# GpSimd setup of the hgrn2/conformer layer kernel: constants, masks, and an accumulating DMA into an SBUF buffer under its own semaphore

A Trainium2 kernel in raw Bass, reviewed for correctness before it was run.

## The reference

~~~python
import jax, jax.numpy as jnp
from jax import lax
import numpy as np
D_MODEL = 2048
BATCH = 1
SEQ = 512
DEPTH = 1
CHUNK = 64
W_A = D_MODEL // 2
W_B = D_MODEL // 2
D_MIX = W_A + W_B
H_A = 8
D_K = W_A // H_A
D_V = W_A // H_A
CONV_WIDTH = 31
N_IN = 4 * W_A + 3 * W_B
EPS = 1e-6
LB_FLOOR = 1e-30
kernel_name = "hgrn2_conformer_hybrid_trunk"
def rmsnorm(x, g):
    xf = x.astype(jnp.float32)
    y = xf * lax.rsqrt(jnp.mean(xf * xf, axis=-1, keepdims=True) + EPS)
    return (y * g.astype(jnp.float32)).astype(x.dtype)
def layernorm(x, g, b):
    xf = x.astype(jnp.float32)
    mu = jnp.mean(xf, axis=-1, keepdims=True)
    var = jnp.mean(jnp.square(xf - mu), axis=-1, keepdims=True)
    y = (xf - mu) * lax.rsqrt(var + EPS)
    return (y * g.astype(jnp.float32) + b.astype(jnp.float32)).astype(x.dtype)
def layer_lower_bounds(lb_logits):
    p = jax.nn.softmax(lb_logits.astype(jnp.float32), axis=0)
    return jnp.cumsum(p, axis=0) - p[0:1]
def hgrn2_mixer(q, fz, iv, lb, norm_g):
    B, T, _ = q.shape
    nc = T // CHUNK
    def heads(u, d):
        return u.astype(jnp.float32).reshape(B, nc, CHUNK, H_A, d).transpose(1, 0, 3, 2, 4)
    lb_h = lb.astype(jnp.float32).reshape(H_A, 1, D_K)
    zq = heads(q, D_K) * (D_K ** -0.5)
    zf = heads(fz, D_K)
    v = heads(iv, D_V)
    log_lb = jnp.log(jnp.maximum(lb_h, LB_FLOOR))
    log_f = jnp.logaddexp(log_lb, jnp.log1p(-lb_h) + jax.nn.log_sigmoid(zf))
    k = (1.0 - lb_h) * jax.nn.sigmoid(-zf)
    causal = jnp.tril(jnp.ones((CHUNK, CHUNK), dtype=bool))[:, :, None]
    def step(S, inp):
        qc, kc, vc, gc = inp
        b = jnp.cumsum(gc, axis=-2)
        diff = b[..., :, None, :] - b[..., None, :, :]
        decay = jnp.where(causal, jnp.exp(jnp.where(causal, diff, 0.0)), 0.0)
        scores = jnp.einsum('bhtk,bhtsk,bhsk->bhts', qc, decay, kc)
        o = jnp.einsum('bhts,bhsv->bhtv', scores, vc) \
            + jnp.einsum('bhtk,bhkv->bhtv', qc * jnp.exp(b), S)
        b_last = b[..., -1:, :]
        S_new = jnp.exp(b_last[..., 0, :])[..., None] * S \
            + jnp.einsum('bhsk,bhsv->bhkv', kc * jnp.exp(b_last - b), vc)
        return S_new, o
    S0 = jnp.zeros((B, H_A, D_K, D_V), jnp.float32)
    _, o = lax.scan(step, S0, (zq, k, v, log_f))
    o = o.transpose(1, 0, 3, 2, 4).reshape(B, T, H_A, D_V)
    o = o * lax.rsqrt(jnp.mean(o * o, axis=-1, keepdims=True) + EPS) * norm_g.astype(jnp.float32)
    return o.reshape(B, T, W_A).astype(q.dtype)
def conformer_conv(u, ug, dw_k, dw_b, ln_g, ln_b):
    a = u * jax.nn.sigmoid(ug)
    y = lax.conv_general_dilated(
        a, dw_k.astype(a.dtype)[:, None, :],
        window_strides=(1,), padding=[(CONV_WIDTH - 1, 0)],
        dimension_numbers=('NWC', 'WIO', 'NWC'), feature_group_count=W_B)
    y = y + dw_b.astype(y.dtype)
    y = layernorm(y, ln_g, ln_b)
    return jax.nn.silu(y)
def setup_inputs(seed: int = 0) -> dict:
    key = jax.random.key(seed)
    ks = jax.random.split(key, 12)
    f32 = jnp.float32
    x = jax.random.normal(ks[0], (BATCH, SEQ, D_MODEL), f32)
    pre_norm_g = 1.0 + 0.05 * jax.random.normal(ks[1], (DEPTH, D_MODEL), f32)
    post_norm_g = 1.0 + 0.05 * jax.random.normal(ks[2], (DEPTH, D_MODEL), f32)
    w_in = jax.random.normal(ks[3], (DEPTH, D_MODEL, N_IN), f32) * D_MODEL ** -0.5
    lb_logits = 0.5 * jax.random.normal(ks[4], (DEPTH, W_A), f32)
    hg_norm_g = 1.0 + 0.05 * jax.random.normal(ks[5], (DEPTH, D_V), f32)
    dw_kernel = jax.random.normal(ks[6], (DEPTH, CONV_WIDTH, W_B), f32) * CONV_WIDTH ** -0.5
    dw_bias = 0.02 * jax.random.normal(ks[7], (DEPTH, W_B), f32)
    conv_ln_g = 1.0 + 0.05 * jax.random.normal(ks[8], (DEPTH, W_B), f32)
    conv_ln_b = 0.02 * jax.random.normal(ks[9], (DEPTH, W_B), f32)
    w_out = jax.random.normal(ks[10], (DEPTH, D_MIX, D_MODEL), f32) * D_MIX ** -0.5
    return {"x": x, "pre_norm_g": pre_norm_g, "post_norm_g": post_norm_g, "w_in": w_in,
            "lb_logits": lb_logits, "hg_norm_g": hg_norm_g, "dw_kernel": dw_kernel,
            "dw_bias": dw_bias, "conv_ln_g": conv_ln_g, "conv_ln_b": conv_ln_b, "w_out": w_out}
def reference(x, pre_norm_g, post_norm_g, w_in, lb_logits, hg_norm_g, dw_kernel,
              dw_bias, conv_ln_g, conv_ln_b, w_out):
    lower_bounds = layer_lower_bounds(lb_logits)
    split_pts = [W_A, 2 * W_A, 3 * W_A, 4 * W_A, 4 * W_A + W_B, 4 * W_A + 2 * W_B]
    for l in range(DEPTH):
        h = rmsnorm(x, pre_norm_g[l])
        proj = jnp.einsum('btd,dn->btn', h, w_in[l].astype(h.dtype))
        q, fz, iv, gate_a, u, ug, gate_b = jnp.split(proj, split_pts, axis=-1)
        o_a = hgrn2_mixer(q, fz, iv, lower_bounds[l], hg_norm_g[l]) * jax.nn.silu(gate_a)
        o_b = conformer_conv(u, ug, dw_kernel[l], dw_bias[l], conv_ln_g[l], conv_ln_b[l]) \
            * jax.nn.silu(gate_b)
        mixed = jnp.concatenate([o_a, o_b], axis=-1)
        y = jnp.einsum('btm,md->btd', mixed, w_out[l].astype(mixed.dtype))
        x = x + rmsnorm(y, post_norm_g[l])
    return x
_drawn_inputs = setup_inputs
def setup_inputs(seed=0):
    import zlib
    import numpy as np
    out = dict(_drawn_inputs(seed))
    spreads = {}
    factors = {'dw_bias': 3.836, 'conv_ln_g': 2.777, 'conv_ln_b': 7.651}
    for name, (base, spread) in spreads.items():
        noise = np.random.default_rng([zlib.crc32(name.encode()), seed]).standard_normal(out[name].shape)
        drawn = base * np.exp(spread * noise) if base else spread * noise
        out[name] = __import__('jax').numpy.asarray(drawn.astype(out[name].dtype))
    for name, factor in factors.items():
        out[name] = (out[name] * factor).astype(out[name].dtype)
    return out
~~~

## The kernel before

This version passed the check below.

Parts that the change does not touch are left out, as marked.

~~~python
from contextlib import ExitStack
import concourse.bass as bass
from concourse import mybir
def build_layer(nc, x, pre_norm_g, post_norm_g, w_in, lb_logits, hg_norm_g, dw_kernel, dw_bias,
                conv_ln_g, conv_ln_b, w_out, out):
    fp32, fp32r, i8 = mybir.dt.float32, mybir.dt.float32r, mybir.dt.int8
    ALU, ACT, AX = mybir.AluOpType, mybir.ActivationFunctionType, mybir.AxisListType
    ds = bass.ds
    P = 128
    _, T, D = x.shape
    W_A = lb_logits.shape[1]
    W_B = dw_bias.shape[1]
    TAPS = dw_kernel.shape[1]
    H = W_A // P
    J = W_B // P
    KT = D // P
    HK = KT // 2
    TT = T // P
    UW = HK * P
    RING = 4
    EPS, LB_FLOOR = 1e-6, 1e-30
    Q_SCALE = float(P) ** -0.5
    LN2_50 = 34.657359027997264
    WARM = 20
    FIRST = (0, 2, 1, 3)
    AHEAD = 2
    CONV_T, HEAD_T = 3, 4
    CONV_U, HEAD_U = 2 * CONV_T, 2 * HEAD_T
    N_HEAD = J * CONV_U
    N_OUT = N_HEAD + H * HEAD_U
    CHUNKS = D // 512
    OUT_U = (W_A + W_B) // (2 * P)
    N_END = N_OUT + CHUNKS * OUT_U
    COL_Q, COL_F, COL_V, COL_GA = 0, W_A, 2 * W_A, 3 * W_A
    COL_U, COL_UG, COL_GB = 4 * W_A, 4 * W_A + W_B, 4 * W_A + 2 * W_B
    CONV_COLS = (COL_UG, COL_U)
    HEAD_COLS = (COL_F, COL_Q, COL_GB, COL_GA)
    VH = 4
    VW = VH * P
    VK = UW // VW
    GROUPS_V = J // VH
    LEVELS = {0: 64, 1: 32, 4: 4}
    MID_K, MID_Q = 2, 3
    WHOLE = 2
    RUN, GROUP = 8, 32
    GROUPS = P // GROUP
    MID_W = [GROUP - RUN * (i + 1) for i in range(3)]
    MID_AT = [GROUPS * sum(MID_W[:i]) for i in range(4)]
    MID = MID_AT[3]
    NEAR = 3 * P // 2
    NEAR_COPIES = 4
    MID_COPIES = 6
    COPIES = NEAR_COPIES + WHOLE + MID_COPIES + 1
    FOUR_MASK, TWO_MASK, NEAR_MASK = MID, MID + P // 2, MID + P
    HALF = T // 2
    PAIRS = [0, 1, 2] + [H // 2 + q for q in range(J // 2)] + [3]
    MIX_AT = [2 * q + r for q in PAIRS for r in range(2)]
    ctx = ExitStack()
    with ctx:
        def sb(name, shape, dt=fp32):
            return ctx.enter_context(nc.sbuf_tensor(name, shape, dt))
        def sems(names):
            return [ctx.enter_context(nc.semaphore(n)) for n in names.split()]
        h_hi = sb("h_hi", [P, KT * T], fp32r)
        h_lo = sb("h_lo", [P, KT * T], fp32r)
        w_raw = sb("w_raw", [P, RING * UW])
        w_hi = sb("w_hi", [P, RING * UW], fp32r)
        w_lo = sb("w_lo", [P, RING * UW], fp32r)
        mix = sb("mix", [P, KT * T])
        gates = sb("gates", [P, J * T])
        work = sb("work", [P, 20 * T + HALF])
        def part(n, k=1):
            return work[:, n * T:(n + k) * T]
        t1, t2, t3, t4 = (part(n) for n in range(4))
        bcum, key, qry, kmod = (part(n) for n in range(4, 8))
        lev = [part(8), part(9), part(10), work[:, 11 * T:12 * T + HALF], work[:, 12 * T + HALF:13 * T + HALF]]
        kdec, qdec, vals, probs, sgate, lnr, state = (
            work[:, n * T + HALF:(n + 1) * T + HALF] for n in range(13, 20))
        SQ_U = 6
        sq_slot = (SQ_U + 3) % RING
        sq_hi = w_hi[:, sq_slot * UW:sq_slot * UW + T]
        sq_lo = w_hi[:, sq_slot * UW + T:sq_slot * UW + 2 * T]
        PADW = TAPS - 1 + T
        apad = [work[:, 10 * T + r * PADW:10 * T + (r + 1) * PADW] for r in range(2)]
        glu = kdec
        grow = work[0:KT, 0:P]
        gcol = work[:, T:T + KT]
        stage = work[:, 4 * T:4 * T + 3 * P]
        ident = sb("ident", [P, P])
        ones = sb("ones", [P, P])
        ones_r = sb("ones_r", [P, P], fp32r)
        near = sb("near", [P, 3 * HALF])[:, :]
        near_even, near_odd, near_two = (near[:, n * HALF:(n + 1) * HALF] for n in range(3))
        mask = sb("mask", [P, NEAR_MASK + P], i8)
        NPAR = TAPS + 4
        par = sb("par", [P, NPAR * J + 1])
        par3 = par[:, 0:NPAR * J].rearrange("p (n j) -> p n j", j=J)
        HGC = NPAR * J
        tap = sb("tap", [P, 2 * (TAPS + 1)])
        lnp = sb("lnp", [P, 2])
        lbw = sb("lbw", [P, 4 * H])
        lbp = sb("lbp", [P, 3 * H])
        hcur = sb("hcur", [P, 3])
        ebl = sb("ebl", [P, TT])
        ssq = sb("ssq", [P, TT * CHUNKS])
        rst = sb("rst", [P, 2 * TT])
        epsb = sb("epsb", [P, 1])
        EPSB = epsb[:, 0:1]
        near_mask = mask[:, NEAR_MASK:]
        banks = ctx.enter_context(nc.psum_tensor("banks", [P, 8 * 512], fp32))
        def bank(n, k=1):
            return banks[:, n * 512:(n + k) * 512]
        def x_pair(th, k):
            return bank(2 + (k // 2) % 6)[:, (k % 2) * 2 * P:(k % 2 + 1) * 2 * P]
        def h_pair(h, th, k):
            return h[:, k * T + th * 2 * P:k * T + (th + 1) * 2 * P]
        LV0, LV1, XB, OB = bank(4), bank(5), bank(6), bank(7)
        (gain_in, par_in, res_in, stored) = sems("gain_in par_in res_in stored")
        x_in = sems("x_in0a x_in0b x_in1a x_in1b x_in2 x_in3")
        raw_in = sems("raw_in0 raw_in1 raw_in2 raw_in3")
        (hi_done, lo_done, unit_done) = sems("hi_done lo_done unit_done")
        (pool_c, ident_ready, masks_ready, par_t, par_ready, lb_v, lb_s) = sems(
            "pool_c ident_ready masks_ready par_t par_ready lb_v lb_s")
        (gain_t, gain_col, eps_ready, x_ss, x_rst, x_scaled, x_tr, x_hi, x_lo, x_sq, x_ln) = sems(
            "gain_t gain_col eps_ready x_ss x_rst x_scaled x_tr x_hi x_lo x_sq x_ln")
        (ug_s, ug_taken, glu_ready, u_taken, gb_taken, tap_ready, tap_done, ysum_done) = sems(
            "ug_s ug_taken glu_ready u_taken gb_taken tap_ready tap_done ysum_done")
        (mean_done, cen_done, csq_done, vacc_done, var_done, lnr_s) = sems(
            "mean_done cen_done csq_done vacc_done var_done lnr_s")
        (ln_x, ln_v, ln_s, ln_sig) = sems("ln_x ln_v ln_s ln_sig")
        (gate_taken, gate_s, gate_ls, gate_sig, gate_ready) = sems(
            "gate_taken gate_s gate_ls gate_sig gate_ready")
        (hc_ready, f_s, f_v, f_la, key_ready, q_taken, v_taken) = sems(
            "hc_ready f_s f_v f_la key_ready q_taken v_taken")
        (lev_d, lev_e, lev_ready, kdec_e, kdec_ready, qdec_e, qdec_ready, ebl_ready) = sems(
            "lev_d lev_e lev_ready kdec_e kdec_ready qdec_e qdec_ready ebl_ready")
        (lev_done, vals_ready, kt_done, kt_taken, probs_done) = sems(
            "lev_done vals_ready kt_done kt_taken probs_done")
        (st_done, st_v, o_done, osq_done, osq_hi, norm_done, rs_s, on_done, head_done) = sems(
            "st_done st_v o_done osq_done osq_hi norm_done rs_s on_done head_done")
        (mhi_done, mlo_done, y_mm, y_taken, y_sq, y_ssum, y_rs, y_out) = sems(
            "mhi_done mlo_done y_mm y_taken y_sq y_ssum y_rs y_out")
        block = ctx.enter_context(nc.Block())
        def cut(t, m, odd):
            return t.rearrange("p (g two m) -> p g two m", two=2, m=m)[:, :, odd, :]
        def mid(t, i, blocks=TT):
            t = t.rearrange("p (c x) -> p c x", c=blocks)[:, :, MID_AT[i]:MID_AT[i + 1]]
            return t.rearrange("p c (g w) -> p c g w", g=GROUPS)
        def after(t, i, blocks=TT):
            return t.rearrange("p (c g x) -> p c g x", c=blocks, g=GROUPS)[:, :, :, RUN * (i + 1):]
        def runs(t, m):
            return t.rearrange("p (g m) -> p g m", m=m)
        def every_block(m, blocks=TT):
            return m.rearrange("p (one t) -> p one t", one=1).broadcast_to([P, blocks, m.shape[1]])
        def out_parts(tt):
            w = 512 if tt == TT - 1 else D
            return [(a, a + w) for a in range(0, D, w)]
        def run_pairs(m):
            return [(2 * m * r, m * r) for r in range(P // (2 * m))]
        def x_tr_count(th, k):
            return k // 4 + 1 if th == 0 else KT // 4 + k // 4 + 1
        def held(eng, value):
            return value if isinstance(value, int) else eng.to_reg(value)
        @block.sync
        def _(sp):
            def load_unit(n, slot, src, width):
                sp.dma_start(w_raw[:, slot * UW:(slot + 1) * UW].rearrange("p (k c) -> p k c", c=width),
                             src.rearrange("(k p) c -> p k c", p=P)).then_inc(raw_in[slot], 16)
            def in_unit(n, slot, half, col):
                load_unit(n, slot, w_in[0, half * UW:(half + 1) * UW, ds(col, P)], P)
            def first_loads():
                for at, n in enumerate(FIRST):
                    in_unit(n, n, n % 2, CONV_COLS[n // 2])
                    if at >= 2:
                        x_load(at)
                par_loads()
            def conv_loads(j):
                for s in range(CONV_U):
                    n = CONV_U * j + s
                    if n < RING:
                        continue
                    sp.wait_ge(raw_in[n % RING], 16 * (n // RING))
                    sp.wait_ge(lo_done, FIRST.index(n - RING) + 1 if n < 2 * RING else n - RING + 1)
                    if s < 4:
                        in_unit(n, n % RING, s % 2, CONV_COLS[s // 2] + j * P)
                    else:
                        k = VK * (2 * (j % VH) + s - 4)
                        load_unit(n, n % RING, w_in[0, k * P:(k + VK) * P, ds(COL_V + j // VH * VW, VW)], VW)
            def x_load(tt):
                if tt < 2:
                    for half in range(2):
                        a, b = half * UW, (half + 1) * UW
                        sp.dma_start(mix[:, tt * D + a:tt * D + b], x[0, tt * P:(tt + 1) * P, a:b]).then_inc(x_in[2 * tt + half], 16)
                else:
                    sp.dma_start(mix[:, tt * D:(tt + 1) * D], x[0, tt * P:(tt + 1) * P, :]).then_inc(x_in[2 + tt], 16)
            def par_loads():
                dwr = dw_kernel[0].rearrange("w (j c) -> (w j) c", c=P)
                R1 = TAPS * J - P
                sp.dma_start(stage[:, 0:P], dwr[0:P, :]).then_inc(par_in, 16)
                sp.dma_start(stage[0:R1, P:2 * P], dwr[P:TAPS * J, :]).then_inc(par_in, 16)
                sp.dma_start(stage[R1:R1 + J, P:2 * P], dw_bias[0].rearrange("(j c) -> j c", c=P)).then_inc(par_in, 16)
                for n, v in enumerate((conv_ln_g, conv_ln_b, lb_logits)):
                    sp.dma_start(stage[n * J:(n + 1) * J, 2 * P:3 * P], v[0].rearrange("(j c) -> j c", c=P)).then_inc(par_in, 16)
                sp.dma_start(stage[3 * J:3 * J + 1, 2 * P:3 * P], hg_norm_g).then_inc(par_in, 16)
            x_load(0)
            x_load(1)
            first_loads()
            for j in range(J):
                conv_loads(j)
            with sp.Fori(0, H) as h:
                for u in range(HEAD_U):
                    n = N_HEAD + HEAD_U * h + u
                    cut_before = held(sp, n - RING + 1)
                    sp.wait_ge(raw_in[u % RING], 16)
                    sp.wait_ge(lo_done, cut_before)
                    in_unit(n, u % RING, u % 2, HEAD_COLS[u // 2] + h * P)
            with sp.Fori(0, CHUNKS) as c:
                for s in range(OUT_U):
                    n = N_OUT + OUT_U * c + s
                    cut_before = held(sp, n - RING + 1)
                    sp.wait_ge(raw_in[s % RING], 16)
                    sp.wait_ge(lo_done, cut_before)
                    load_unit(n, s % RING, w_out[0, 2 * P * PAIRS[s]:2 * P * (PAIRS[s] + 1), ds(c * 512, 512)], 512)
            parts = 0
            for tt in range(TT):
                for a, b in out_parts(tt):
                    parts += 1
                    sp.wait_ge(y_out, parts)
                    sp.dma_start(out[0, tt * P:(tt + 1) * P, a:b], mix[:, tt * D + a:tt * D + b]).then_inc(stored, 16)
            sp.wait_ge(stored, 16 * parts)
        @block.gpsimd
        def _(pool):
            g = nc.gpsimd
            count = [0]
            def link(ins):
                count[0] += 1
                ins.then_inc(pool_c, 1)
                pool.wait_ge(pool_c, count[0])
            link(g.memset(ones[:], 1.0))
            link(g.memset(ident[:], 1.0))
            g.affine_select(out=ident[:], in_=ident[:], pattern=[[-1, P]], compare_op=ALU.is_equal,
                            fill=0.0, base=0, channel_multiplier=1).then_inc(ident_ready, 1)
            link(g.memset(mask[:], 1))
            def lo_unit(n, s):
                if not (isinstance(n, int) and n < RING):
                    pool.wait_ge(hi_done, n + 1)
                a = slice(s * UW, (s + 1) * UW)
                g.tensor_tensor(w_lo[:, a], w_raw[:, a], w_hi[:, a].bitcast(fp32), ALU.subtract).then_inc(lo_done, 1)
            def mask_step(n, second):
                if n < 3:
                    w = mask[:, MID_AT[n]:MID_AT[n + 1]].rearrange("p (g w) -> p g w", g=GROUPS)
                    first, then = [[-GROUP, GROUPS], [0, MID_W[n]]], [[GROUP, GROUPS], [0, MID_W[n]]]
                    low, base = -RUN * n, RUN * (n + 1) - 1
                elif n < 5:
                    m, at = ((4, FOUR_MASK), (2, TWO_MASK))[n - 3]
                    w = mask[:, at:at + P // 2].rearrange("p (g m) -> p g m", m=m)
                    first, then = [[-2 * m, P // (2 * m)], [0, m]], [[2 * m, P // (2 * m)], [0, m]]
                    low, base = 0, m - 1
                else:
                    w = near_mask.rearrange("p (g m) -> p g m", m=2)
                    first, then = [[-2, P // 2], [0, 2]], [[2, P // 2], [1, 2]]
                    low, base = 0, 0
                if not second:
                    return g.affine_select(out=w, in_=w, pattern=first, compare_op=ALU.is_ge, fill=0.0, base=low,
                                           channel_multiplier=1)
                return g.affine_select(out=w, in_=w, pattern=then, compare_op=ALU.is_ge, fill=0.0, base=base,
                                       channel_multiplier=-1)
            PEEL = 3
            for at, n in enumerate(FIRST):
                pool.wait_ge(hi_done, at + 1)
                lo_unit(n, n)
            for n in range(RING, PEEL * RING):
                lo_unit(n, n % RING)
                if 4 <= n < 10:
                    link(mask_step(n - 4, False))
                    link(mask_step(n - 4, True))
            g.memset(probs, 0.0).then_inc(masks_ready, 1)
            with pool.Fori(PEEL, N_END // RING) as i:
                for s in range(RING):
                    lo_unit(RING * i + s, s)
        @block.scalar
        def _(act):
            A = nc.scalar.activation
            def hi_unit(n, slot, q, first=False, squares=None):
                act.wait_ge(raw_in[slot], 16 * (q + 1))
                if squares is not None:
                    act.wait_ge(norm_done, squares)
                if not first:
                    act.wait_ge(unit_done, n - RING + 1)
                a = slice(slot * UW, (slot + 1) * UW)
                A(w_hi[:, a], w_raw[:, a], ACT.Copy).then_inc(hi_done, 1)
            def softplus_of_abs(src, tmp, sem, base):
                A(tmp, src, ACT.Abs).then_inc(sem, 1)
                act.wait_ge(sem, base + 1)
                A(tmp, tmp, ACT.Exp, scale=-1.0).then_inc(sem, 1)
                act.wait_ge(sem, base + 2)
                A(tmp, tmp, ACT.Ln, bias=1.0).then_inc(sem, 1)
            nc.scalar.preload_act_table_set("natural_log_exp_and_others")
            act.dma_start(grow, pre_norm_g[0].rearrange("(k c) -> k c", c=P)).then_inc(gain_in, 16)
            def x_root(tt, sums):
                act.wait_ge(x_ss, sums)
                A(rst[:, tt:tt + 1], ssq[:, tt:tt + 1], ACT.Ln, scale=1.0 / D, bias=EPSB).then_inc(x_ln, 1)
                act.wait_ge(x_ln, tt + 1)
                A(rst[:, tt:tt + 1], rst[:, tt:tt + 1], ACT.Exp, scale=-0.5).then_inc(x_rst, 1)
            def x_stats_halves(tt):
                for half in range(2):
                    act.wait_ge(x_in[2 * tt + half], 16)
                    A(gates[:, half * UW:(half + 1) * UW], mix[:, tt * D + half * UW:tt * D + (half + 1) * UW], ACT.Square,
                      accum_out=ssq[:, 4 + 2 * tt + half:5 + 2 * tt + half]).then_inc(x_sq, 1)
                act.wait_ge(x_sq, 2 * tt + 2)
                A(ssq[:, tt:tt + 1], ssq[:, 4 + 2 * tt:5 + 2 * tt], ACT.Identity,
                  bias=ssq[:, 5 + 2 * tt:6 + 2 * tt]).then_inc(x_ss, 1)
                x_root(tt, tt + 1)
            def x_hi_part(th, k):
                act.wait_ge(x_tr, x_tr_count(th, k))
                A(h_pair(h_hi, th, k), x_pair(th, k), ACT.Copy, scale=gcol[:, k:k + 1]).then_inc(x_hi, 1)
            act.wait_ge(eps_ready, 1)
            x_stats_halves(0)
            x_stats_halves(1)
            hi_unit(0, 0, 0, first=True)
            act.wait_ge(gain_col, 1)
            for k in range(4):
                x_hi_part(0, k)
            hi_unit(2, 2, 0, first=True)
            for k in range(4, 12):
                x_hi_part(0, k)
            hi_unit(1, 1, 0, first=True)
            for k in range(12, KT):
                x_hi_part(0, k)
            hi_unit(3, 3, 0, first=True)
            act.wait_ge(x_in[5], 16)
            A(gates[:, D:2 * D], mix[:, 3 * D:4 * D], ACT.Square, accum_out=ssq[:, 3:4]).then_inc(x_ss, 1)
            x_root(2, 4)
            x_root(3, 4)
            for k in range(KT):
                x_hi_part(1, k)
            act.wait_ge(lb_v, 1)
            A(lbw[:, 0:H], lbw[:, 0:H], ACT.Exp).then_inc(lb_s, 1)
            act.wait_ge(lb_v, 5)
            A(lbp[:, 0:H], lbw[:, H:2 * H], ACT.Ln, scale=-1.0, bias=1.0).then_inc(lb_s, 1)
            A(lbw[:, 3 * H:4 * H], lbw[:, 2 * H:3 * H], ACT.Ln).then_inc(lb_s, 1)
            def take_v(i):
                act.wait_ge(unit_done, CONV_U * VH * (i + 1))
                for a in range(VH):
                    A(mix[:, (VH * i + a) * T:(VH * i + a + 1) * T].rearrange("p (c k) -> p c k", k=P),
                      bank(4, TT).rearrange("p (c n) -> p c n", n=512)[:, :, a * P:(a + 1) * P], ACT.Copy).then_inc(v_taken, 1)
            def conv_channel(j):
                for s in range(CONV_U):
                    n = CONV_U * j + s + AHEAD
                    if n >= RING:
                        hi_unit(n, n % RING, n // RING)
                    if s == 0 and j and j % VH == 0:
                        take_v(j // VH - 1)
                    if s == 2:
                        act.wait_ge(unit_done, CONV_U * j + 2)
                        if j:
                            act.wait_ge(u_taken, j)
                        softplus_of_abs(bank(0), glu, ug_s, 3 * j)
                    if s == 3:
                        act.wait_ge(ug_taken, j + 1)
                        A(glu, glu, ACT.Exp).then_inc(glu_ready, 1)
            for j in range(J):
                conv_channel(j)
            def ln_square(j):
                act.wait_ge(cen_done, J)
                if j >= 2:
                    act.wait_ge(vacc_done, j - 1)
                A((t1, t2)[j % 2], mix[:, (H + j) * T:(H + j + 1) * T], ACT.Square).then_inc(csq_done, 1)
            def ln_rstd():
                act.wait_ge(var_done, 1)
                A(lnr, bank(3), ACT.Ln, scale=1.0 / W_B, bias=EPSB).then_inc(lnr_s, 1)
                act.wait_ge(lnr_s, 1)
                A(lnr, lnr, ACT.Exp, scale=-0.5).then_inc(lnr_s, 1)
            def ln_tile(j, s):
                if s == 0:
                    act.wait_ge(gb_taken, j + 1)
                    act.wait_ge(ln_v, 7 * j + 2)
                    A(t3, t1, ACT.Abs).then_inc(ln_s, 1)
                    A(t4, gates[:, ds(j * T, T)], ACT.Abs).then_inc(ln_s, 1)
                    act.wait_ge(ln_s, 4 * j + 2)
                    A(part(2, 2), part(2, 2), ACT.Exp, scale=-1.0).then_inc(ln_s, 1)
                    act.wait_ge(ln_s, 4 * j + 3)
                    A(part(2, 2), part(2, 2), ACT.Ln, bias=1.0).then_inc(ln_s, 1)
                if s == 1:
                    act.wait_ge(ln_v, 7 * j + 5)
                    A(t3, t3, ACT.Exp).then_inc(ln_sig, 1)
            def own(h, u, first):
                base = N_HEAD + HEAD_U * h
                if u == 2:
                    act.wait_ge(unit_done, base + 2)
                    if not first:
                        act.wait_ge(head_done, h - 1) if not isinstance(h, int) or h > 1 else None
                    softplus_of_abs(bank(0), t1, f_s, 3 * h)
                if u == 3:
                    act.wait_ge(f_v, 8 * h + 2)
                    if not first:
                        act.wait_ge(kdec_ready, h)
                        act.wait_ge(qdec_ready, h)
                    A(key, t3, ACT.Exp, scale=-1.0, bias=hcur[:, 0:1]).then_inc(key_ready, 1)
                    A(t1, t2, ACT.Abs, bias=hcur[:, 2:3]).then_inc(f_la, 1)
                    act.wait_ge(f_la, 3 * h + 1)
                    A(t1, t1, ACT.Exp, scale=-1.0).then_inc(f_la, 1)
                    act.wait_ge(f_la, 3 * h + 2)
                    A(t1, t1, ACT.Ln, bias=1.0).then_inc(f_la, 1)
                if u == 4:
                    act.wait_ge(unit_done, base + 4)
                    if not first:
                        act.wait_ge(lev_done, 4 * h - 3)
                    A(near_odd, cut(bank(1), 1, 1)[:, :, 0], ACT.Copy, scale=Q_SCALE)
                    A(qry, bank(1), ACT.Copy, scale=Q_SCALE).then_inc(q_taken, 1)
                    for n in range(4):
                        act.wait_ge(lev_d, 7 * h + n + 1)
                        A(lev[n], lev[n], ACT.Exp).then_inc(lev_e, 1)
                if u == 5:
                    act.wait_ge(lev_d, 7 * h + 5)
                    A(lev[4], lev[4], ACT.Exp).then_inc(lev_e, 1)
                    act.wait_ge(lev_d, 7 * h + 6)
                    even_two = near.rearrange("p (x w) -> p x w", x=3)[:, 0::2, :]
                    A(even_two, even_two, ACT.Exp).then_inc(lev_e, 1)
                    act.wait_ge(lev_d, 7 * h + 7)
# ... lines 421 to 541 left out
        def _(dve):
            V = nc.vector
# ... lines 544 to 551 left out
            def x_lo_part(th, k):
                dve.wait_ge(x_hi, KT * th + 2 * (k // 2) + 2)
                V.scalar_tensor_tensor(h_pair(h_lo, th, k), x_pair(th, k), gcol[:, k:k + 1], h_pair(h_hi, th, k).bitcast(fp32),
                                       ALU.mult, ALU.subtract).then_inc(x_lo, 1)
            dve.wait_ge(ident_ready, 1)
            V.tensor_copy(ones_r[:, :], ones[:, :])
            dve.wait_ge(gain_t, 1)
# ... lines 559 to 565 left out
            V.tensor_tensor_reduce(gates[:, 0:D], mix[:, 2 * D:3 * D], mix[:, 2 * D:3 * D], scale=1.0, scalar=0.0,
                                   op0=ALU.mult, op1=ALU.add, accum_out=ssq[:, 2:3]).then_inc(x_ss, 1)
            x_scale(2)
            x_scale(3)
            for k in range(KT):
                x_lo_part(1, k)
            dve.wait_ge(par_t, 1)
            V.tensor_copy(par[:, :], bank(2)[:, 0:NPAR * J + 1]).then_inc(par_ready, 1)
            dve.wait_ge(par_ready, 1)
            lgt = par3[:, TAPS + 3, :]
            V.tensor_tensor(lbw[:, 0:H], lgt, lgt, ALU.subtract).then_inc(lb_v, 1)
            dve.wait_ge(lb_s, 1)
            V.reciprocal(lbw[:, H:2 * H], lbw[:, 0:H]).then_inc(lb_v, 1)
            dve.wait_ge(lb_v, 2)
            V.tensor_tensor(lbw[:, 0:H], lbw[:, 0:H], lbw[:, H:2 * H], ALU.mult).then_inc(lb_v, 1)
            dve.wait_ge(lb_v, 3)
            V.tensor_tensor(lbw[:, H:2 * H], lbw[:, 0:H], lbw[:, 0:H], ALU.subtract).then_inc(lb_v, 1)
            dve.wait_ge(lb_v, 4)
            V.tensor_scalar(lbw[:, 2 * H:3 * H], lbw[:, H:2 * H], LB_FLOOR, 2.0 ** 50, ALU.max, ALU.mult).then_inc(lb_v, 1)
            dve.wait_ge(lb_s, 3)
            V.tensor_scalar(lbp[:, H:2 * H], lbw[:, 3 * H:4 * H], LN2_50, None, ALU.subtract).then_inc(lb_v, 1)
            dve.wait_ge(lb_v, 6)
            V.tensor_tensor(lbp[:, 2 * H:3 * H], lbp[:, 0:H], lbp[:, H:2 * H], ALU.subtract).then_inc(lb_v, 1)
            def conv_taps(j, r, a, b):
                acc = bank(2 + r)
                tp = tap[:, r * (TAPS + 1):(r + 1) * (TAPS + 1)]
                for w in range(a, b):
                    src = apad[r][:, w:w + T]
                    if w == 0:
                        V.tensor_scalar(acc, src, tp[:, 0:1], tp[:, TAPS:TAPS + 1], ALU.mult, ALU.add).then_inc(tap_done, 1)
                    else:
                        dve.wait_ge(tap_done, TAPS * j + w)
                        dst = acc if w < TAPS - 1 else mix[:, ds((H + j) * T, T)]
                        V.scalar_tensor_tensor(dst, src, tp[:, w:w + 1], acc, ALU.mult, ALU.add).then_inc(tap_done, 1)
            def add_to_sum(j, first):
                dve.wait_ge(tap_done, TAPS * (j + 1))
# ... lines 602 to 604 left out
                else:
                    dve.wait_ge(ysum_done, j)
                    V.tensor_tensor(lnr, lnr, y, ALU.add).then_inc(ysum_done, 1)
            def finish_conv(j, r, s, first):
                a, b = ((11, 17), (17, 23), (23, 27), (27, TAPS))[s]
# ... lines 610 to 634 left out
            def centre():
                dve.wait_ge(mean_done, 1)
                for j in range(J):
                    y = mix[:, (H + j) * T:(H + j + 1) * T]
                    V.scalar_tensor_tensor(y, bank(2), -1.0 / W_B, y, ALU.mult, ALU.add).then_inc(cen_done, 1)
            def add_squares(j0, j1):
                for j in range(j0, j1):
                    dve.wait_ge(csq_done, j + 1)
                    sq = (t1, t2)[j % 2]
                    if j:
                        dve.wait_ge(vacc_done, j)
                        V.tensor_tensor(t3, t3, sq, ALU.add).then_inc(vacc_done, 1)
                    else:
                        V.tensor_copy(t3, sq).then_inc(vacc_done, 1)
            def ln_tile(j, s, first):
                y = mix[:, ds((H + j) * T, T)]
                gb = gates[:, ds(j * T, T)]
                if s == 0:
# ... lines 653 to 657 left out
                    dve.wait_ge(ln_x, j + 1)
                    V.tensor_scalar(t1, t1, lnp[:, 0:1], lnp[:, 1:2], ALU.mult, ALU.add).then_inc(ln_v, 1)
                if s == 1:
                    dve.wait_ge(ln_s, 4 * (j + 1))
                    V.scalar_tensor_tensor(t3, t1, 0.0, t3, ALU.min, ALU.subtract).then_inc(ln_v, 1)
                    V.scalar_tensor_tensor(t4, gb, 0.0, t4, ALU.min, ALU.subtract).then_inc(ln_v, 1)
                    dve.wait_ge(ln_v, 7 * j + 4)
                    V.tensor_tensor(t3, t3, t4, ALU.add).then_inc(ln_v, 1)
                    V.tensor_tensor(t2, t1, gb, ALU.mult).then_inc(ln_v, 1)
                if s == 2:
# ... lines 668 to 670 left out
            def own(h, u, first):
                base = N_HEAD + HEAD_U * h
                if u == 2:
# ... lines 674 to 677 left out
                    V.scalar_tensor_tensor(t2, bank(0), 0.0, t1, ALU.min, ALU.subtract).then_inc(f_v, 1)
                    V.scalar_tensor_tensor(t3, bank(0), 0.0, t1, ALU.max, ALU.add).then_inc(f_v, 1)
                if u == 3:
                    dve.wait_ge(f_la, 3 * h + 1)
                    dve.wait_ge(hc_ready, h + 1)
                    V.tensor_scalar(t2, t2, hcur[:, 0:1], hcur[:, 1:2], ALU.add, ALU.max).then_inc(f_v, 1)
                    dve.wait_ge(f_la, 3 * h + 3)
                    dve.wait_ge(f_v, 8 * h + 3)
                    V.tensor_tensor(t2, t2, t1, ALU.add).then_inc(f_v, 1)
                    dve.wait_ge(f_v, 8 * h + 4)
                    if not first:
                        dve.wait_ge(qdec_e, h)
                    for c in range(TT):
                        v = slice(c * P, (c + 1) * P)
                        V.tensor_tensor_scan(bcum[:, v], ones[:, :], t2[:, v], 0.0, ALU.mult, ALU.add).then_inc(f_v, 1)
                    dve.wait_ge(f_v, 8 * h + 8)
                    level_diffs(0, 4)
# ... lines 695 to 746 left out
            def take_scores(g, k, src):
                if k:
                    copied = held(dve, COPIES * g + k)
                    dve.wait_ge(masks_ready, 1)
                    dve.wait_ge(probs_done, copied)
                if k < NEAR_COPIES:
# ... lines 753 to 785 left out
            def late(g, u, first, last=False):
# ... lines 787 to 792 left out
                if 1 <= u <= 4:
                    scored = held(dve, 4 * g + u)
                    used = held(dve, g)
                    dve.wait_ge(masks_ready, 1)
                    dve.wait_ge(lev_done, scored)
                    if u == 1 and not first:
# ... lines 799 to 802 left out
                if u == 4:
# ... lines 804 to 808 left out
                    for c in range(1, TT - 1):
                        dve.wait_ge(st_v, (TT - 1) * g + c)
                        V.scalar_tensor_tensor(state[:, c * P:(c + 1) * P], state[:, (c - 1) * P:c * P], ebl[:, c:c + 1],
                                               XB[:, c * P:(c + 1) * P], ALU.mult, ALU.add).then_inc(st_v, 1)
                if u == SQ_U and not last:
                    dve.wait_ge(osq_hi, g + 1)
# ... lines 815 to 821 left out
            for u in range(HEAD_U):
# ... lines 823 to 827 left out
                if u >= 6:
                    add_squares(J // 2 * (u - 6), J // 2 * (u - 5))
            dve.wait_ge(masks_ready, 1)
            def head_rest(h, first):
                for u in range(HEAD_U):
# ... lines 833 to 869 left out
            for tt in range(TT):
                dve.wait_ge(y_sq, TT * (CHUNKS - 1) + tt + 1)
                V.tensor_reduce(rst[:, TT + tt:TT + tt + 1], ssq[:, tt * CHUNKS:(tt + 1) * CHUNKS], AX.X, ALU.add).then_inc(y_ssum, 1)
                take_y(CHUNKS - 1, tt)
                dve.wait_ge(y_rs, 2 * (tt + 1))
                dve.wait_ge(y_taken, TT * (CHUNKS - 1) + tt + 1)
                for a, b in out_parts(tt):
                    y = mix[:, tt * D + a:tt * D + b]
                    V.scalar_tensor_tensor(y, y, rst[:, tt:tt + 1], work[:, 4 * T + tt * D + a:4 * T + tt * D + b],
                                           ALU.mult, ALU.add).then_inc(y_out, 1)
        @block.tensor
        def _(pe):
            mm = nc.tensor.matmul
            pe.wait_ge(ident_ready, 1)
            def keep_warm(n):
                for _ in range(n):
# ... lines 886 to 934 left out
            for n in range(RING):
# ... lines 936 to 942 left out
                if n == 1:
# ... lines 944 to 947 left out
                    nc.tensor.transpose(bank(2)[:, 2 * P:2 * P + last], stage[0:last, 2 * P:3 * P],
                                        ident[0:last, 0:last]).then_inc(par_t, 1)
            def project(n, slot, half, b):
                pe.wait_ge(lo_done, n + 1)
# ... lines 952 to 989 left out
            def slot(g, u, first, last=False):
                if u == 0:
# ... lines 992 to 994 left out
                    for c in range(TT):
                        lv = (LV0, LV1)[c // 2][:, (c % 2) * NEAR:(c % 2 + 1) * NEAR]
                        ins = mm(lv.rearrange("p (x w) -> p x w", x=3), kmod[:, c * P:(c + 1) * P],
                                 near.rearrange("p (x c w) -> p x c w", x=3, c=TT)[:, :, c, :], start=True, stop=True)
                    ins.then_inc(lev_done, 1)
                if 1 <= u <= 3:
# ... lines 1001 to 1110 left out
_INS = ["x", "pre_norm_g", "post_norm_g", "w_in", "lb_logits", "hg_norm_g", "dw_kernel", "dw_bias",
        "conv_ln_g", "conv_ln_b", "w_out"]
def kernel(**inputs):
# ... lines 1114 to 1118 left out
    for name in _INS:
        a = np.ascontiguousarray(inputs[name])
        arrays[f"in_{name}"] = a
        args.append(nc.dram_tensor(f"in_{name}", a.shape, mybir.dt.from_np(a.dtype), kind="ExternalInput").ap())
    shape = inputs["x"].shape
    args.append(nc.dram_tensor("out_y", shape, mybir.dt.float32, kind="ExternalOutput").ap())
# ... lines 1125 to 1128 left out
~~~

## The change

The change brings the accumulating form of DMA into the GpSimd setup. It clears the first 512 columns of `near`, adds a 128 x 512 block of `x` onto them with a DMA issued from the Pool queue, and waits on a dedicated semaphore before the weight-splitting work starts. The buffer is scratch that every head fills afresh, so the layer's result is meant to stay the same.

~~~diff
--- before.py
+++ after.py
@@ -118,10 +118,10 @@
         (gain_in, par_in, res_in, stored) = sems("gain_in par_in res_in stored")
         x_in = sems("x_in0a x_in0b x_in1a x_in1b x_in2 x_in3")
         raw_in = sems("raw_in0 raw_in1 raw_in2 raw_in3")
         (hi_done, lo_done, unit_done) = sems("hi_done lo_done unit_done")
-        (pool_c, ident_ready, masks_ready, par_t, par_ready, lb_v, lb_s) = sems(
-            "pool_c ident_ready masks_ready par_t par_ready lb_v lb_s")
+        (pool_t, pool_c, ident_ready, masks_ready, par_t, par_ready, lb_v, lb_s) = sems(
+            "pool_t pool_c ident_ready masks_ready par_t par_ready lb_v lb_s")
         (gain_t, gain_col, eps_ready, x_ss, x_rst, x_scaled, x_tr, x_hi, x_lo, x_sq, x_ln) = sems(
             "gain_t gain_col eps_ready x_ss x_rst x_scaled x_tr x_hi x_lo x_sq x_ln")
         (ug_s, ug_taken, glu_ready, u_taken, gb_taken, tap_ready, tap_done, ysum_done) = sems(
             "ug_s ug_taken glu_ready u_taken gb_taken tap_ready tap_done ysum_done")
@@ -240,8 +240,11 @@
             link(g.memset(ident[:], 1.0))
             g.affine_select(out=ident[:], in_=ident[:], pattern=[[-1, P]], compare_op=ALU.is_equal,
                             fill=0.0, base=0, channel_multiplier=1).then_inc(ident_ready, 1)
             link(g.memset(mask[:], 1))
+            link(g.memset(near[:, 0:512], 0.0))
+            pool.dma_start(near[:, 0:512], x[0, 0:128, 0:512], accum_op=ALU.add).then_inc(pool_t, 16)
+            pool.wait_ge(pool_t, 16)
             def lo_unit(n, s):
                 if not (isinstance(n, int) and n < RING):
                     pool.wait_ge(hi_done, n + 1)
                 a = slice(s * UW, (s + 1) * UW)
~~~

## The check

The check is the build for the chip, then a run in the instruction-level simulator with its race detector on. The run must end, and the outputs must be finite and agree with the reference within bounds. The ways it can end:

A. it passes
B. a data race: two accesses to the same memory (SBUF, PSUM or DRAM) that nothing orders, a PSUM bank conflict among them
C. a semaphore race: a wait that different increments can meet, or an increment or clear that is not ordered with a wait and can change what the wait sees
D. deadlock or hang: instructions wait on each other for ever, whether the build finds the cycle, the simulator stops, or the run times out
E. NaN or inf turns up in an output or on the way
F. wrong values: finite, but they differ from the reference by more than the check allows
G. a read of memory that was never written or still holds another tile's data, or an access out of bounds
H. the build refuses the kernel: no space, an operand or instruction that the hardware rules do not allow, or a check of the builder such as low-precision accumulation
I. the chip stops the program with an error

## The review, before the run

**Memset, then accumulate.** An accumulating DMA reads its destination, so the bytes must already be written and visible. `link(g.memset(near[:, 0:512], 0.0))` increments `pool_c`, and Pool waits for the new count before it issues the DMA. This is the fourth link, so the wait is for 4. The later `mask_step` links take their values from the same `count[0]`, so they shift up by one consistently. In the visible code only Pool waits on `pool_c`.

**DMA completion.** `pool_t` has one producer, `.then_inc(pool_t, 16)`, and one wait, `pool.wait_ge(pool_t, 16)`. The full 16 means all data has landed. No second DMA shares the semaphore, so no other increment can satisfy the wait.

**Later users of `near`.** This is the place that deserves the least trust, because a stray early access would be a race.
- The visible users are the head stage: ACT's `A(near_odd, ...)`, the exponentials on `even_two`, and PE's level matmul.
- ACT's first write follows `act.wait_ge(unit_done, base + 4)`, with `base = N_HEAD = 48` for head 0.
- PE raises `unit_done` for a unit after `pe.wait_ge(lo_done, n + 1)`.
- Every `lo_done` increment comes from `lo_unit`, which Pool issues after the `pool_t` wait. The chain is DMA, Pool, `lo_done`, PE, `unit_done`, ACT.
- DVE's head writes follow from projected data and `f_v`, which hang on the same chain.
- Setup borrows `gates`, `work` and `mix` as scratch. No visible setup line touches `near`, and the earlier version had no visible initialisation of it.

**Values left behind.** `HALF` is 256, so columns 0 to 511 are `near_even` and `near_odd`. ACT copies all 256 columns of `near_odd` in each head. `near_even` must be produced before its exponential, since the earlier version had nothing else to put there. The block of `x` is therefore overwritten before any use. `near_two` is not touched.

**Shapes and dtypes.** `near` is 768 fp32 columns, so 512 fit. The source `x[0, 0:128, 0:512]` is 128 x 512 fp32, with no cast. Each destination element is named once. Rows are 2 KiB contiguous, and 512 elements stay under the 2048-element compute limit. `x` is only read elsewhere, so DRAM holds no conflict.

**Legality.** The Trainium skill's DMA page ties per-element accumulation to the software descriptor generator, meaning GpSimd, which is the issuing engine here. Destinations in SBUF are allowed.

**Space.** No tensor is added. The SBUF tensors sum to about 212,620 bytes per partition. The skill's SBUF page gives about 208 KiB (212,992 bytes) after the descriptor scratch. The existing layout therefore already leaves room for the ring a Pool DMA needs, although the constructor call is not shown.

**Semaphores.** There are 96 named ones after the change, well below 256. The unpacking has eight targets and eight names, and `pool_t` collides with nothing.

**Deadlock.** The DMA depends only on an external input and on Pool's own memset. `ident_ready` is incremented before it, so PE and DVE start as before. Pool reaches its first `hi_done` wait a few microseconds later. PE and SP merely wait longer on `lo_done`, ACT on `unit_done`, and none of them feeds the DMA.

**Mask and probs path.** `masks_ready` still follows all mask links. The ident `affine_select` is unchanged, and neither new instruction reads it.

**Numerics.** The sum is 0 + x, finite, and discarded. The arithmetic that reaches `out` is unchanged.

The remaining doubt is a builder objection to the accumulating form, or a hidden early use of `near` in lines not shown.

A 87%, B 3%, C 1%, D 1%, E 0.5%, F 1.5%, G 1%, H 4.5%, I 0.5%

Forecast: A

## The result

The version passed the check.

## An earlier try

An earlier version of this change read memory that it had not written, or went out of bounds:

~~~text
RuntimeError: Attempt to read data for sbuf tensor near (id: 17) accessed memory that's uninitialized
~~~

From that version to this one:

~~~diff
--- before.py
+++ after.py
@@ -235,18 +235,19 @@
             def link(ins):
                 count[0] += 1
                 ins.then_inc(pool_c, 1)
                 pool.wait_ge(pool_c, count[0])
             link(g.memset(ones[:], 1.0))
             link(g.memset(ident[:], 1.0))
             g.affine_select(out=ident[:], in_=ident[:], pattern=[[-1, P]], compare_op=ALU.is_equal,
                             fill=0.0, base=0, channel_multiplier=1).then_inc(ident_ready, 1)
             link(g.memset(mask[:], 1))
+            link(g.memset(near[:, 0:512], 0.0))
             pool.dma_start(near[:, 0:512], x[0, 0:128, 0:512], accum_op=ALU.add).then_inc(pool_t, 16)
             pool.wait_ge(pool_t, 16)
             def lo_unit(n, s):
                 if not (isinstance(n, int) and n < RING):
                     pool.wait_ge(hi_done, n + 1)
                 a = slice(s * UW, (s + 1) * UW)
                 g.tensor_tensor(w_lo[:, a], w_raw[:, a], w_hi[:, a].bitcast(fp32), ALU.subtract).then_inc(lo_done, 1)
             def mask_step(n, second):
                 if n < 3:
~~~

## Which parts matter

Each of these was run through the same check:

- the change without its part at lines 244 to 244 (from `def lo_unit(n, s):`) of the kernel before: passed the check

## Why

**The destination is written before it is read.** An accumulating DMA reads its destination and adds to it. `near` has no visible writer before the head stage, so the add needs those bytes written first, and zeros if the sum is to equal the block of `x`. `link(g.memset(near[:, 0:512], 0.0))` supplies it over the same 512 columns that the DMA names.

The earlier try decides this point. It had the same DMA and wait without the memset, and it stopped with `Attempt to read data for sbuf tensor near (id: 17) accessed memory that's uninitialized`. Adding that one line is the whole difference to the version that passed. A memset over fewer columns would leave part of the destination unwritten and should meet the same refusal; this was not run.

**The memset is finished before the DMA starts.** `link` attaches `ins.then_inc(pool_c, 1)` and then issues `pool.wait_ge(pool_c, count[0])`. The links before it are `ones`, `ident` and `mask`, so this is the fourth, and Pool waits for 4 before `pool.dma_start(...)`. A bare `g.memset(...)` there would leave the DMA's read unordered with the memset's write; not run. The later `mask_step` links draw on the same counter, so their values move up together.

**The DMA is finished before anyone else uses `near`.** `pool.wait_ge(pool_t, 16)` asks for the full increment of the only DMA on `pool_t`. All `lo_unit` calls come after that wait in Pool's code, and they are the visible source of `lo_done`.

The tensor engine's `project` begins with `pe.wait_ge(lo_done, n + 1)`. For head 0 the base is `N_HEAD` = 8 × 6 = 48, and the scalar engine's first visible write to `near` follows `act.wait_ge(unit_done, base + 4)`, a count of 52. Without the `pool_t` wait, this chain would carry Pool's progress but not the DMA's completion; not run.

**The deposited values do not reach the output.** Columns 0 to 511 are `near_even` and `near_odd`, since `HALF` is 256. The kernel before passed with no visible initialisation of `near`, and the earlier try shows that the simulator tracks unwritten bytes of this very tensor. Reads of these columns in that run of the kernel before must therefore have followed some write by the kernel itself.

The run without the added block at line 244 also passed. The block is thus not needed for the result, and with it in place the output still agrees within bounds.

**Legality and room.** The DMA is issued from Pool, copies fp32 to fp32, and names each destination element once. The source `x[0, 0:128, 0:512]` is only read elsewhere in the visible code. No tensor is added, and the listed SBUF tensors come to 212,620 bytes per partition, under the limit of about 212,800. The passing build shows that `accum_op=ALU.add` is accepted here.

**What is not settled.** No run compares `near` itself with `x` after the add, so the correctness of the accumulated sum is not tested by the output. The producers of `near_even` and `near_two` are in lines left out, and their ordering is known only through the passing race detector.

## On a chip

No chip run is shown. The Trainium skill's page "DMA: Bandwidth & Descriptors" says nothing holds the destination's bytes between an accumulating DMA's read and its write, and that the full semaphore increment means the data has landed; the two waits in the code follow that rule for the accesses shown. How long the Pool-issued DMA delays the first `lo_unit` on a chip is open, and nothing shown measures it.

## The review in hindsight

The forecast was right. The deciding step was the first one: "An accumulating DMA reads its destination, so the bytes must already be written and visible." The review then tied the memset to the `pool_c` wait and counted it as the fourth link. The earlier try failed at exactly this place when the memset was missing.

The second useful step was the chain "DMA, Pool, `lo_done`, PE, `unit_done`, ACT", which orders the DMA before the first visible head use.

The closing doubt about "a hidden early use of `near`" was wider than needed. For reads ahead of any write it could have been mostly closed at once: the kernel before passed without a visible initialisation, and the simulator refuses unwritten bytes in the reads that it checks, so such a read would likely already have failed. An early write in the lines left out, with any read that follows it, had to stay open. The other doubt, a builder objection to the accumulating form, was answered by the runs, not by the code shown.

## What to carry to other kernels

Treat the destination of an accumulating DMA as an input: find the instruction that wrote every byte of it, and the semaphore wait or explicit drain between that write and the DMA's issue. Then find the wait for the DMA's full increment and follow it to the next engine that uses the same bytes. When scratch is given a new early writer, a version that passed without it, in a simulator that refuses unwritten bytes, shows that the reads so checked had writers of their own; still check that the new writer is ordered against each of those writes and against every read.
